# A change to a kernel

A Trainium2 kernel in Tile for eight cores. Each change is traced through the code before it is run; then its result is given, and at the end why.

## The inputs

From the reference program:

~~~python
D_MODEL = 1024
BATCH = 1
SEQ = 256
DEPTH = 2
D_MIX = D_MODEL
GLA_WIDTH = D_MODEL // 4
N_GLA_HEADS = 4
GLA_DV = GLA_WIDTH // N_GLA_HEADS
GLA_DK = GLA_DV // 2
GLA_Q = N_GLA_HEADS * GLA_DK
GLA_V = N_GLA_HEADS * GLA_DV
GLA_RANK = 16
GATE_TEMP = 16.0
GLA_CHUNK = 64
DIFF_WIDTH = D_MODEL // 2
DIFF_DQK = 64
N_DIFF_HEADS = DIFF_WIDTH // (2 * DIFF_DQK)
DIFF_DV = 2 * DIFF_DQK
DIFF_QK = N_DIFF_HEADS * 2 * DIFF_DQK
DIFF_V = N_DIFF_HEADS * DIFF_DV
Q_BLOCK = 128
NUM_BUCKETS = 32
MAX_DISTANCE = 128
CONV_CH = D_MODEL // 4
CONV_K = 31
D_FF = 2816
PLE_DIM = 256
NORM_EPS = 1e-6
IN_SPLIT_SIZES = (GLA_Q, GLA_Q, GLA_V, GLA_V, GLA_RANK, GLA_RANK,
                  DIFF_QK, DIFF_QK, DIFF_V, CONV_CH, CONV_CH)
D_IN = GLA_Q * 2 + GLA_V * 2 + GLA_RANK * 2 + DIFF_QK * 2 + DIFF_V + CONV_CH * 2
kernel_name = "hybrid_gla_diffattn_conformer_encoder"
~~~

The reference program's inputs, by name, type and shape, before any split over the cores:

~~~text
x: bfloat16 [1, 256, 1024]
p: bfloat16 [2, 1, 256, 256]
ffn1_norm: bfloat16 [2, 1024]
ffn1_w_gate: bfloat16 [2, 1024, 2816]
ffn1_w_up: bfloat16 [2, 1024, 2816]
ffn1_w_down: bfloat16 [2, 2816, 1024]
mix_norm: bfloat16 [2, 1024]
w_in: bfloat16 [2, 1024, 2848]
w_out: bfloat16 [2, 1024, 1024]
gla_gk_up_f: bfloat16 [2, 16, 128]
gla_gk_bias_f: bfloat16 [2, 128]
gla_gk_up_b: bfloat16 [2, 16, 128]
gla_gk_bias_b: bfloat16 [2, 128]
gla_out_norm: bfloat16 [2, 64]
diff_q_norm: bfloat16 [2, 64]
diff_k_norm: bfloat16 [2, 64]
diff_lambda: bfloat16 [2, 4, 64]
diff_out_norm: bfloat16 [2, 128]
rel_bias: bfloat16 [32, 4, 2]
conv_dw_w: bfloat16 [2, 31, 256]
conv_dw_b: bfloat16 [2, 256]
conv_norm_g: bfloat16 [2, 256]
conv_norm_b: bfloat16 [2, 256]
ffn2_norm: bfloat16 [2, 1024]
ffn2_w_gate: bfloat16 [2, 1024, 2816]
ffn2_w_up: bfloat16 [2, 1024, 2816]
ffn2_w_down: bfloat16 [2, 2816, 1024]
ple_norm: bfloat16 [2, 1024]
ple_w_gate: bfloat16 [2, 1024, 1024]
ple_w_proj: bfloat16 [2, 256, 1024]
~~~

## The kernel

This version passes the check below. Parts that the changes do not touch are left out, as marked.

~~~python
import math
import numpy as np
import ml_dtypes
import concourse.bass as bass
from concourse import mybir
BF = mybir.dt.bfloat16
F32 = mybir.dt.float32
A = mybir.AluOpType
F = mybir.ActivationFunctionType
AX = mybir.AxisListType
MESH = ("core_a", "core_b", "hbm")
HEAD = ("core_a", "core_b")
G8 = [list(range(8))]
EPS = 1e-6
def input_shard_spec():
    return {
        "x": (None, MESH, None),
        "p": (None, None, MESH, None),
        "ffn1_w_gate": (None, None, MESH),
        "ffn1_w_up": (None, None, MESH),
        "ffn1_w_down": (None, MESH, None),
        "ffn2_w_gate": (None, None, MESH),
# ... lines 23 to 30 left out
def _bucket(rel):
    n = np.abs(rel)
    q = np.log(np.maximum(n, 1).astype(np.float32) / np.float32(8)) / np.float32(math.log(16.0))
    large = 8 + (q.astype(np.float32) * np.float32(8)).astype(np.int32)
    large = np.minimum(large, 15)
    return (rel > 0).astype(np.int32) * 16 + np.where(n < 8, n, large)
def _bf(a):
    return np.ascontiguousarray(np.asarray(a, np.float32).astype(ml_dtypes.bfloat16))
def _constants():
    eye = np.eye(128)
    blk = np.kron(np.eye(2), np.ones((64, 64))) / 64
    rep = np.zeros((128, 128))
    for r in range(32):
        rep[r, r::32] = 1
    mats = np.concatenate(
        [eye, np.full((128, 128), 1 / 1024), np.full((128, 128), 1 / 128), blk, np.full((128, 128), 1 / 256), rep,
         eye - 1 / 256, np.full((128, 128), -1 / 256)], 1)
    oneh = np.zeros((32, 512))
    for i in range(511):
        oneh[_bucket(np.array(255 - i)), i] = 1
    tok = np.arange(256)
    dirs = np.zeros((4, 128, 528))
    part = np.arange(128)
    for i in range(4):
        d, odd = i % 2, i // 2
        for pr in range(2):
            j = 128 * pr + part
            dirs[i, :, 256 * pr:256 * pr + 256] = tok[None, :] >= j[:, None] if d == 0 else tok[None, :] <= j[:, None]
        sg = 1.0 - 2.0 * d
        dirs[i, part, 512 + part // 32 + d] = -sg / 16
        dirs[i, :, 517] = sg / 16
        dirs[i, :, 518] = (part % 32) // 16 == d
        dirs[i, d, 519] = 1
        dirs[i, :, 520 + odd] = 1
        dirs[i, :, 522] = -sg / 16
    return _bf(mats), _bf(oneh), _bf(dirs)
def kernel(tc, ins, outs):
    nc = tc.nc
    pid = nc.partition_id()
    head = pid // 2
    par = pid % 2
    c_mats, c_oneh, c_dirs = _constants()
    d_mats = nc.inline_tensor(c_mats, name="c_mats")
    d_oneh = nc.inline_tensor(c_oneh, name="c_oneh")
    d_dirs = nc.inline_tensor(c_dirs, name="c_dirs")
    d_bias = nc.dram_tensor("bias_scr", [2, 512], BF, kind="Internal")
    import contextlib
    with contextlib.ExitStack() as st:
        cp = st.enter_context(tc.sbuf_pool(name="cp", bufs=1))
        wf = st.enter_context(tc.sbuf_pool(name="wf", bufs=2))
        wm = st.enter_context(tc.sbuf_pool(name="wm", bufs=1))
        ap = st.enter_context(tc.sbuf_pool(name="ap", bufs=2))
        mp = st.enter_context(tc.sbuf_pool(name="mp", bufs=1))
        xp = st.enter_context(tc.sbuf_pool(name="xp", bufs=2))
        pw = st.enter_context(tc.psum_pool(name="pw", bufs=7))
        pj = st.enter_context(tc.psum_pool(name="pj", bufs=1))
        st.enter_context(tc.manual_schedule())
        _body(tc, nc, ins, outs, pid, head, par, cp, wf, wm, ap, mp, xp, pw, pj, d_mats, d_oneh, d_dirs, d_bias)
def _body(tc, nc, ins, outs, pid, head, par, cp, wf, wm, ap, mp, xp, pw, pj, d_mats, d_oneh, d_dirs, d_bias):
    V, S, T, P = nc.vector, nc.scalar, nc.tensor, nc.gpsimd
    mm = T.matmul
    def psum(name):
        return pw.tile([128, 512], F32, name=name, tag="ps")
    def raw(i):
        return i.ins if hasattr(i, "ins") else i
    def after(dma, inst):
        if inst is not None:
            tc.add_manual_dep(raw(dma), raw(inst).name,
                              mybir.DependencyInfo(mybir.DependencyClass.Sync, mybir.DependencyReason.DATA), reason="load slot")
    mats = cp.tile([128, 1024], BF, name="mats")
    xin = cp.tile([32, 1024], BF, name="xin")
    grow = cp.tile([48, 128], BF, name="grow")
    grow0 = cp.tile([16, 128], BF, name="grow0")
    gains = cp.tile([128, 4, 2, 8], BF, name="gains")
    relb = cp.tile([32, 2], BF, name="relb")
    oneh = cp.tile([32, 512], BF, name="oneh")
    nc.sync.dma_start(out=xin[:], in_=ins["x"][0, :, :])
    nc.sync.dma_start(out=mats[:, 0:256], in_=d_mats[:, 0:256])
    S.dma_start(out=grow0[:], in_=ins["ffn1_norm"].rearrange("l (b p) -> (l b) p", b=8))
    ident, o1024, o128, blk64, o256, rep, cen, ncen = (mats[:, 128 * i:128 * i + 128] for i in range(8))
    eps = cp.tile([128, 1], F32, name="eps")
    V.memset(eps[:], EPS)
    weights = {}
    def stage_ffn(l, which):
        wg = wf.tile([128, 8, 352], BF, name="wg", tag="wg")
        wu = wf.tile([128, 8, 352], BF, name="wu", tag="wu")
        wd = wf.tile([128, 3, 1024], BF, name="wd", tag="wd")
        weights[which, l] = (wg, wu, wd)
        def gu(t, k):
            src = ins[f"{which}_w_{k}"][l].rearrange("(b p) f -> p b f", b=8)
            return lambda g, eng=nc.sync: after(eng.dma_start(out=t[:], in_=src), g)
        def down(g, eng=nc.sync):
            src = ins[f"{which}_w_down"][l]
            after(eng.dma_start(out=wd[:, 0:2, :], in_=src[0:256, :].rearrange("(t p) f -> p t f", p=128)), g)
            after(eng.dma_start(out=wd[0:96, 2, :], in_=src[256:352, :]), g)
        return dict(g=gu(wg, "gate"), u=gu(wu, "up"), d=down)
    def stage_mix(l):
        w = ins["w_in"][l].rearrange("(b p) f -> p b f", b=8)
        wo = ins["w_out"][l]
        t = dict(
            gq=wm.tile([128, 8, 32], BF, name="w_gq"), gk=wm.tile([128, 8, 32], BF, name="w_gk"),
            low=wm.tile([128, 8, 32], BF, name="w_low"), go=wm.tile([128, 8, 256], BF, name="w_go"),
            dq=wm.tile([128, 8, 128], BF, name="w_dq"), dk=wm.tile([128, 8, 128], BF, name="w_dk"),
            v=wm.tile([128, 8, 192], BF, name="w_v"), cv=wm.tile([128, 8, 512], BF, name="w_cv"),
            od=wm.tile([128, 4, 1024], BF, name="w_od", tag="w_od"), og=wm.tile([128, 2, 1024], BF, name="w_og"),
            oc=wm.tile([128, 2, 1024], BF, name="w_oc"), gqr=wm.tile([128, 8, 4, 32], BF, name="w_gqr"))
        weights["mix", l] = t
        def ld(dst, src):
            return lambda g: after(nc.sync.dma_start(out=dst, in_=src), g)
        return dict(
            go=ld(t["go"][:], w[:, :, 512:768]),
            low=ld(t["low"][:], w[:, :, 768:800]),
            gq=ld(t["gq"][:], w[:, :, bass.ds(head * 32, 32)]),
            gk=ld(t["gk"][:], w[:, :, bass.ds(head * 32 + 128, 32)]),
            dk=ld(t["dk"][:], w[:, :, bass.ds(head * 128 + 1312, 128)]),
            dq=ld(t["dq"][:], w[:, :, bass.ds(head * 128 + 800, 128)]),
            v0=ld(t["v"][:, :, 0:64], w[:, :, bass.ds(head * 64 + 256, 64)]),
            v1=ld(t["v"][:, :, 64:192], w[:, :, bass.ds(head * 128 + 1824, 128)]),
            ca=ld(t["cv"][:, :, 0:256], w[:, :, 2336:2592]),
            cg=ld(t["cv"][:, :, 256:512], w[:, :, 2592:2848]),
            oc=ld(t["oc"][:], wo[768:1024, :].rearrange("(t p) f -> p t f", p=128)),
            od=ld(t["od"][:], wo[256:768, :].rearrange("(t p) f -> p t f", p=128)),
            og=ld(t["og"][:], wo[0:256, :].rearrange("(t p) f -> p t f", p=128)))
    def stage_ple(l):
        g = wm.tile([128, 8, 1024], BF, name="w_pg", tag="w_pg")
        q = wm.tile([128, 2, 1024], BF, name="w_pp")
        weights["ple", l] = (g, q)
        src = ins["ple_w_gate"][l].rearrange("(b p) f -> p b f", b=8)
        def piece(i):
            return lambda s: after(nc.sync.dma_start(out=g[:, 2 * i:2 * i + 2, :], in_=src[:, 2 * i:2 * i + 2, :]), s)
        out = {f"g{i}": piece(i) for i in range(4)}
        out["q"] = lambda s: after(nc.sync.dma_start(out=q[:], in_=ins["ple_w_proj"][l].rearrange("(b p) f -> p b f", b=2)), s)
        return out
    def run(st, keys, g=None):
        for k in keys.split():
            st[k](g)
    f1 = [None, None]
# ... lines 168 to 176 left out
    cw = cp.tile([68, 256], BF, name="cw")
    nrows = cp.tile([8, 128], BF, name="nrows")
    dirs = cp.tile([128, 528], BF, name="dirs")
    upr = cp.tile([32, 2, 32], BF, name="upr")
    brow = cp.tile([2, 2, 32], BF, name="brow")
    lamt = cp.tile([128, 2, 4, 64], BF, name="lamt")
    pin = cp.tile([32, 2, 256], BF, name="pin")
    tab = cp.tile([2, 512], BF, name="tab")
# ... lines 185 to 194 left out
    def mixer_params():
        d(out=mats[:, 256:1024], in_=d_mats[:, 256:1024])
        d(out=dirs[:], in_=d_dirs[bass.ds(pid % 4, 1), :, :].rearrange("o p f -> (o p) f"))
        d(out=upr[0:16, :, :], in_=ins["gla_gk_up_f"].rearrange("l r d -> r l d"))
        d(out=upr[16:32, :, :], in_=ins["gla_gk_up_b"].rearrange("l r d -> r l d"))
        d(out=brow[0:1, :, :], in_=ins["gla_gk_bias_f"][:, :].unsqueeze(0))
        d(out=brow[1:2, :, :], in_=ins["gla_gk_bias_b"][:, :].unsqueeze(0))
    def late_params():
        d(out=lamt[:], in_=ins["diff_lambda"][:, :, :].partition_broadcast(128))
        d(out=pin[:], in_=ins["p"][:, 0, :, :].rearrange("l t f -> t l f"))
    class Group:
        def __init__(self, outs):
            self.cm = tc.collective(replica_groups=G8, shared_outs=outs, sems=len(outs))
            self.cc = self.cm.__enter__()
            self.i = 0
        def close(self):
            self.cm.__exit__(None, None, None)
        def send(self, dst, src, **kw):
            sem = self.cc.sems[self.i]
            self.i += 1
            inc = self.cc.remote_dma_broadcast_einops(dst, src, remote_sem=sem, **kw)
            self.cc.wait_inc(sem, inc, acquire=[dst])
        def gather(self, dst, src):
            self.send(dst, src, repeat="R p f -> S p R f")
        def alltoall(self, dst, src):
            self.send(dst, src, rearrange="R p S f -> S p R f")
    scratch = pj.tile([128, 512], F32, name="scratch")
    junk = cp.tile([128, 512], BF, name="junk")
    V.memset(junk[:], 0.5)
    def warm(n):
        for _ in range(n):
            mm(scratch[:], junk[:, 0:128], junk[:], start=True, stop=True)
    def rstd_of(ss_ps, n, name, parts=128):
        ln = ap.tile([128, n], F32, name=name + "_ln")
        rs = ap.tile([128, n], F32, name=name + "_rs")
        S.activation(ln[0:parts, :], ss_ps, F.Ln, bias=eps[0:parts, :])
        S.activation(rs[0:parts, :], ln[0:parts, :], F.Exp, scale=-0.5)
        return rs
    def norm_front(x, gi, l, xg):
        sq = ap.tile([128, 8, 16], BF, name="n_sq")
        S.activation(sq[:], x[:], F.Square)
        V.tensor_tensor(out=xg[:], in0=x[:], in1=gains[:, gi, l, :].unsqueeze(2).to_broadcast([128, 8, 16]), op=A.mult)
        def rstd():
            ps = psum("n_ps")
            for b in range(8):
                mm(ps[:, 0:16], o1024, sq[:, b, :], start=b == 0, stop=b == 7)
            return rstd_of(ps[:, 0:16], 16, "n")
        return rstd
    def norm(x, gi, l, h_out):
        xg = ap.tile([128, 8, 16], F32, name="n_xg")
        rs = norm_front(x, gi, l, xg)()
        return V.tensor_tensor(out=h_out, in0=xg[:], in1=rs[:].unsqueeze(1).to_broadcast([128, 8, 16]), op=A.mult)
    def sigmoid(e, g):
        S.activation(e, g, F.Exp, scale=-1.0)
        S.activation(e, e, F.Ln, bias=1.0)
        S.activation(e, e, F.Exp, scale=-1.0)
    hT = cp.tile([128, 10, 8, 32], BF, name="hT")
    V.memset(hT[:, 0, :, :], 0.0)
# ... lines 253 to 255 left out
    class Ffn:
        def __init__(self, l, which, gi):
            self.l, self.gi = l, gi
            self.wg, self.wu, self.wd = weights[which, l]
            self.hF = [xp.tile([128, 8, 8, 16], BF, name=f"hF{s}") for s in range(2)]
            self.r = [xp.tile([128, 8, 128], BF, name=f"r{s}") for s in range(2)]
            self.acts = [None, None]
            self.silu = [None, None]
        def bufs(self):
            return [self.hF[0][:], self.hF[1][:], self.r[0][:], self.r[1][:]]
        def N(self, s, x, cc):
            h = ap.tile([128, 8, 16], BF, name=f"h{s}")
            i = norm(x, self.gi, self.l, h[:])
            cc.gather(self.hF[s][:].rearrange("p r b t -> p r (b t)"), h[:].rearrange("p b t -> p (b t)"))
            return i
        spans = ((0, 256, 128), (256, 352, 96))
        def project(self, w, ps, s, i, on_start=nothing):
            lo, hi, n = self.spans[i]
            for j in range(lo, hi, n):
                for b in range(8):
                    k = mm(ps[0:n, j - lo:j - lo + 128], w[:, b, j:j + n], self.hF[s][:, :, b, :], start=b == 0, stop=b == 7)
                    if j == 0 and b == 0:
                        on_start(k)
        def gate(self, s, on_start=nothing):
            gc, e = [], []
            for i in range(2):
# ... lines 282 to 284 left out
                gc.append(ap.tile([128, c], F32, name=f"f_gc{i}"))
                e.append(ap.tile([128, c], F32, name=f"f_e{i}"))
                V.tensor_scalar(out=gc[i][0:n, :], in0=ps[0:n, 0:c], scalar1=-43.0, scalar2=None, op0=A.max)
            for src, fn, kw in ((gc, F.Exp, dict(scale=-1.0)), (e, F.Ln, dict(bias=1.0)), (e, F.Exp, dict(scale=-1.0))):
                for i in range(2):
                    n = self.spans[i][2]
# ... lines 291 to 295 left out
        def up(self, s, on_start=nothing):
# ... lines 297 to 301 left out
            for i in range(2):
                n, c = self.spans[i][2], 256 >> i
                a = ap.tile([128, c], BF, name=f"f_a{i}")
# ... lines 305 to 308 left out
        def D(self, s, cc):
            y = xp.tile([128, 8, 8, 16], BF, name=f"y{s}")
            dn = [psum("f_pd") for _ in range(2)]
            for t, (a, n) in enumerate(self.acts[s]):
                for b in range(8):
                    mm(dn[b // 4][:, 128 * (b % 4):128 * (b % 4) + 128], self.wd[0:n, t, 128 * b:128 * b + 128], a,
                       start=t == 0 and b % 4 == 0, stop=t == 2, skip_group_check=True)
                    if t == 2 and b % 4 == 3:
                        dst = y[:, :, b - 3:b + 1, :].rearrange("p s b t -> p b s t")
                        src = dn[b // 4][:].rearrange("p (b s t) -> p b s t", b=4, s=8)
                        if b == 7:
                            last = S.copy(out=dst, in_=src)
                        else:
                            V.tensor_copy(out=dst, in_=src)
            cc.alltoall(self.r[s][:], y[:].rearrange("p s b t -> p s (b t)"))
            return last
        def U(self, s, x, on_sum=nothing):
            ps = psum("f_sum")
            for k in range(8):
                i = mm(ps[:, 0:128], ident, self.r[s][:, k, :], start=k == 0, stop=k == 7)
                if k == 0:
                    on_sum(i)
            xn = ap.tile([128, 8, 16], F32, name=f"x{s}")
            V.scalar_tensor_tensor(out=xn[:].rearrange("p b t -> p (b t)"), in0=ps[:, 0:128], scalar=0.5,
                                   in1=x[:].rearrange("p b t -> p (b t)"), op0=A.mult, op1=A.add)
            return xn
    ones2 = cp.tile([2, 256], BF, name="ones2")
    KZ = cp.tile([128, 4, 64], BF, name="KZ")
    ysend = cp.tile([128, 8, 48], BF, name="ysend")
    V.memset(ones2[:], 1.0)
    V.memset(KZ[:], 0.0)
    C = cp.tile([128, 257], F32, name="C")
    V.memset(C[:, 0:1], 0.0)
    V.memset(ysend[:], 0.0)
    warm(3)
    xh = [ap.tile([128, 8, 16], F32, name=f"x{s}") for s in range(2)]
    xps = pw.tile([128, 8, 32], BF, name="xps", tag="ps")
    for b in range(8):
        T.transpose(xps[:, b, :], xin[:, 128 * b:128 * b + 128], ident[0:32, 0:32])
    for s in range(2):
        V.tensor_copy(out=xh[s][:], in_=xps[:, :, 16 * s:16 * s + 16])
    gps = pw.tile([128, 16], BF, name="gps", tag="ps")
    T.transpose(gps[:], grow0[:], ident[0:16, 0:16])
    V.tensor_copy(out=gains[:, 0].rearrange("p l b -> p (l b)"), in_=gps[:])
    cwT = cp.tile([128, 2, 68], BF, name="cwT")
    cpar = cp.tile([128, 2, 6], F32, name="cpar")
    sg = cp.tile([128, 6], F32, name="sg")
    pT = cp.tile([128, 2, 2, 32], BF, name="pT")
    up = cp.tile([128, 2, 4, 32], BF, name="up")
    bias2 = cp.tile([2, 2, 4, 32], BF, name="bias2")
    bias = cp.tile([128, 2, 256], BF, name="bias")
    nlam = cp.tile([128, 2], F32, name="nlam")
    nT = cp.tile([128, 8], F32, name="nT")
    def setup_gains():
        ps = pw.tile([128, 48], BF, name="gps2", tag="ps")
        T.transpose(ps[:], grow[:], ident[0:48, 0:48])
        V.tensor_copy(out=gains[:, 1:4].rearrange("p i l b -> p (i l b)"), in_=ps[:])
    def setup_taps():
        ps = pw.tile([128, 2, 68], BF, name="cwps", tag="ps")
        for k in range(2):
            T.transpose(ps[:, k, :], cw[:, 128 * k:128 * k + 128], ident[0:68, 0:68])
        V.tensor_copy(out=cwT[:], in_=ps[:])
        V.tensor_copy(out=cpar[:], in_=ps[:, :, 62:68])
    def setup_bias():
        ps = psum("bps")
        mm(ps[0:2, 0:512], relb[:], oneh[:], start=True, stop=True)
        V.tensor_copy(out=tab[:], in_=ps[0:2, 0:512])
        d(out=d_bias[:, :], in_=tab[:])
    def setup_bias_read():
        for m in range(2):
            d(out=bias[:, m, :],
              in_=bass.AP(tensor=d_bias[:, :].tensor, offset=512 * m, ap=[[32, 8], [1, 16], [1, 256 + 16]])[:, :, bass.ds(par * 16, 256)])
    def setup_rest():
        V.tensor_copy(out=sg[:], in_=dirs[:, 517:523])
        ps = pw.tile([128, 8], BF, name="nps", tag="ps")
        T.transpose(ps[:], nrows[:], ident[0:8, 0:8])
        V.tensor_copy(out=nT[:], in_=ps[:])
        V.tensor_scalar(out=nT[:, 0:2], in0=nT[:, 0:2], scalar1=0.125, scalar2=None, op0=A.mult)
        for l in range(2):
            li = 0.8 - 0.6 * math.exp(-0.3 * l)
            V.tensor_scalar(out=nT[:, 6 + l:7 + l], in0=nT[:, 6 + l:7 + l], scalar1=1.0 - li, scalar2=None, op0=A.mult)
        ups = psum("ups")
        mm(ups[:, 0:64], rep[0:32, :], upr[:].rearrange("r l d -> r (l d)"), start=True, stop=True)
        for l in range(2):
            V.tensor_scalar(out=up[:, l, :, :], in0=ups[:, 32 * l:32 * l + 32].unsqueeze(1).to_broadcast([128, 4, 32]),
                            scalar1=sg[:, 1:2], scalar2=None, op0=A.mult)
            V.tensor_scalar(out=bias2[:, l, :, :], in0=brow[:, l, :].unsqueeze(1).to_broadcast([2, 4, 32]),
                            scalar1=sg[0:2, 2:3], scalar2=None, op0=A.mult)
    def setup_pT():
        pps = pw.tile([128, 2, 2, 32], BF, name="pps", tag="ps")
        for l in range(2):
            for kb in range(2):
                T.transpose(pps[:, l, kb, :], pin[:, l, 128 * kb:128 * kb + 128], ident[0:32, 0:32])
        V.tensor_copy(out=pT[:], in_=pps[:])
    def setup_lambda():
        lpr = cp.tile([128, 4, 64], F32, name="lpr")
        lsm = cp.tile([128, 4], F32, name="lsm")
        lv = lamt[:].rearrange("p l (a b) d -> p (l a) b d", b=2)
        V.tensor_tensor(out=lpr[:], in0=lv[:, :, 0, :], in1=lv[:, :, 1, :], op=A.mult)
        V.tensor_reduce(out=lsm[:], in_=lpr[:], axis=AX.X, op=A.add)
        S.activation(lsm[:], lsm[:], F.Exp)
        for l in range(2):
            li = 0.8 - 0.6 * math.exp(-0.3 * l)
            V.scalar_tensor_tensor(out=nlam[:, l:l + 1], in0=lsm[:, 2 * l + 1:2 * l + 2], scalar=-li, in1=lsm[:, 2 * l:2 * l + 1],
                                   op0=A.add, op1=A.subtract)
    class Diag:
        def __init__(self, l):
            self.l = l
            self.todo = [(k, t) for k in range(2) for t in range(0, 31, 2)]
            self.dg = wm.tile([128, 2, 31, 128], BF, name="diag")
        def build(self, n, eng=None):
            for _ in range(n):
                if self.todo:
                    k, t = self.todo.pop(0 if eng is None else -1)
                    m = min(2, 31 - t)
                    (eng or V).tensor_tensor(
                        out=self.dg[:, k, t:t + m, :], in0=ident.unsqueeze(1).to_broadcast([128, m, 128]),
                        in1=cwT[:, k, 31 * self.l + t:31 * self.l + t + m].unsqueeze(2).to_broadcast([128, m, 128]), op=A.mult)
    diag = [None, None]
    def mixer_norm(x, l, s, h):
        norm(x, 1, l, h[:, :, 16 * s:16 * s + 16])
    def mixer(x, h, l, on_wait=nothing, on_start=nothing, on_sent=nothing):
        w = weights["mix", l]
        dg = diag[l].dg
        yr = mp.tile([128, 8, 48], BF, name="yr")
# ... lines 434 to 436 left out
        z = zps[:, 0:256]
        mm(z, bias2[:, l, :, :].rearrange("p m d -> p (m d)"), ones2[:], start=True, stop=False)
        sc = [psum(f"m_s{m}") for m in range(2)]
        for m in range(2):
            mm(sc[m][:, 0:256], ident, bias[:, m, ::-1], start=True, stop=False)
        warm(6)
        on_wait()
        dps = psum("m_qk")
        for b in range(8):
            i = mm(dps[:, 256:384], w["dq"][:, b, :], hS[:, :, b, bass.ds(par * 16, 16)], start=b == 0, stop=b == 7)
            if b == 0:
                on_start(i)
        for b in range(8):
            mm(dps[:, 0:256], w["dk"][:, b, :], hS[:, :, b, :], start=b == 0, stop=b == 7)
        lps = psum("m_low")
        for i in range(2):
            for j in range(4):
                b = 2 * j + i
                mm(lps[32 * j:32 * j + 32, 0:256], w["low"][:, b, :], hS[:, :, b, :], start=i == 0, stop=i == 1,
                   tile_position=(0, 32 * j))
        sq = mp.tile([128, 384], BF, name="m_sq")
        S.activation(sq[:], dps[:, 0:384], F.Square)
        lowT = mp.tile([128, 256], BF, name="lowT")
        V.tensor_copy(out=lowT[:], in_=lps[:, 0:256])
        cps = [psum("m_cg"), psum("m_ca")]
        def conv_in(i):
            for b in range(8):
                mm(cps[1 - i // 2][:, 96 * (i % 2):96 * (i % 2) + 96], w["cv"][:, b, 128 * i:128 * i + 128], hT[:, bass.ds(pid, 3), b, :],
                   start=b == 0, stop=b == 7)
        conv_in(2)
        mm(z, up[:, l, :, :].rearrange("p m d -> p (m d)"), lowT[:], start=False, stop=True)
        sps = lps
        mm(sps[:, 0:384], blk64, sq[:], start=True, stop=True)
        conv_in(3)
        az = mp.tile([128, 256], F32, name="az")
        mz = mp.tile([128, 256], F32, name="mz")
        S.activation(az[:], z, F.Abs)
        V.tensor_scalar(out=mz[:], in0=z, scalar1=0.0, scalar2=None, op0=A.min)
        ln = mp.tile([128, 384], F32, name="m_ln")
        rs = mp.tile([128, 384], F32, name="m_rs")
        S.activation(ln[:], sps[:, 0:384], F.Ln, bias=eps[:])
        S.activation(az[:], az[:], F.Exp, scale=-1.0)
        S.activation(rs[:], ln[:], F.Exp, scale=-0.5)
        S.activation(az[:], az[:], F.Ln, bias=1.0)
        ce = mp.tile([128, 192], F32, name="c_e")
        kn = mp.tile([128, 256], BF, name="kn")
        qn = mp.tile([128, 128], BF, name="qn")
        V.scalar_tensor_tensor(out=qn[:], in0=dps[:, 256:384], scalar=nT[:, l:l + 1], in1=rs[:, 256:384], op0=A.mult, op1=A.mult)
        V.scalar_tensor_tensor(out=kn[:], in0=dps[:, 0:256], scalar=nT[:, 2 + l:3 + l], in1=rs[:, 0:256], op0=A.mult, op1=A.mult)
        V.tensor_tensor_scan(out=C[:, 1:257], data0=mz[:], data1=az[:], initial=0.0, op0=A.add, op1=A.subtract)
        c5 = mp.tile([128, 5], F32, name="c5")
        c0 = mp.tile([128, 1], F32, name="c0")
        V.scalar_tensor_tensor(out=c5[:], in0=C[:, 0:257:64], scalar=1.0, in1=dirs[:, 512:517], op0=A.mult, op1=A.mult, accum_out=c0[:])
        EQ = mp.tile([128, 256], F32, name="EQ")
        S.activation(EQ[:], C[:, bass.ds((pid + 1) % 2, 256)], F.Exp, scale=sg[:, 0:1], bias=c0[:])
        V.tensor_scalar(out=ce[:], in0=cps[0][:, 0:192], scalar1=-43.0, scalar2=None, op0=A.max)
        nc0 = mp.tile([128, 1], F32, name="nc0")
        V.tensor_scalar(out=nc0[:], in0=c0[:], scalar1=-1.0, scalar2=None, op0=A.mult)
        WK = mp.tile([128, 256], F32, name="WK")
        S.activation(WK[:], C[:, bass.ds((pid + 1) % 2, 256)], F.Exp, scale=sg[:, 5:6], bias=nc0[:])
        conv_in(0)
        conv_in(1)
        qps = psum("m_q")
        for b in range(8):
            mm(qps[:, 0:256], w["gqr"][:, b, :, :].rearrange("p m d -> p (m d)"), hS[:, :, b, :], start=b == 0, stop=b == 7)
        for m in range(2):
            g = slice(64 * m, 64 * m + 64)
            mm(sc[m][:, 0:256], qn[g, :], kn[g, :], start=False, stop=True)
        for b in range(8):
            for m in range(4):
                mm(qps[32 * m:32 * m + 32, 256:320], w["gk"][:, b, :], hS[:, 2 * m:2 * m + 2, b, :], start=b == 0, stop=b == 7,
                   tile_position=(0, 32 * m))
        vps = psum("m_v")
        def values(k):
            for b in range(8):
                for j in range(4):
                    mm(vps[32 * j:32 * j + 32, 192 * k:192 * k + 192], hS[:, 4 * k + j, b, :], w["v"][:, b, :],
                       start=b == 0, stop=b == 7, tile_position=(0, 32 * j))
        values(0)
        kps = psum("m_k")
        u = mp.tile([128, 2, 96], BF, name="u")
        def conv_taps(k):
            for t in range(31):
                mm(kps[:, 32 * k:32 * k + 32], dg[:, k, t, :], u[:, k, 17 + t:49 + t], start=t == 0, stop=t == 30)
        pr = mp.tile([128, 2, 256], BF, name="pr")
        nmx = mp.tile([128, 2], F32, name="nmx")
        den = mp.tile([128, 2], F32, name="den")
        dsm = mp.tile([128, 2, 128], BF, name="dsm")
        Q = mp.tile([128, 256], BF, name="Q")
        for m in range(2):
            V.tensor_reduce(out=nmx[:, m:m + 1], in_=sc[m][:, 0:256], axis=AX.X, op=A.max, negate=True)
            S.activation(pr[:, m, :], sc[m][:, 0:256], F.Exp, bias=nmx[:, m:m + 1], accum_out=den[:, m:m + 1])
        for m in range(4):
            g = slice(32 * m, 32 * m + 32)
            V.scalar_tensor_tensor(out=KZ[g, m, :], in0=qps[g, 256:320], scalar=32.0 ** -0.5, in1=WK[g, 64 * m:64 * m + 64],
                                   op0=A.mult, op1=A.mult)
        V.scalar_tensor_tensor(out=Q[:], in0=EQ[:], scalar=1.0, in1=qps[:, 0:256], op0=A.min, op1=A.mult)
        sigmoid(ce[:], ce[:])
        V.tensor_tensor(out=u[:].rearrange("p k t -> p (k t)"), in0=cps[1][:, 0:192], in1=ce[:], op=A.mult)
        values(1)
        vsb = mp.tile([128, 2, 192], BF, name="vsb")
        S.copy(out=vsb[:], in_=vps[:, 0:384].rearrange("p (k f) -> p k f", k=2))
        conv_taps(0)
        aps = [psum("m_A0"), psum("m_A1")]
        for k in range(2):
            mm(aps[k][:, 0:256], KZ[:, 2 * k:2 * k + 2, :].rearrange("p m c -> p (m c)"), Q[:], start=True, stop=True)
        V.reciprocal(den[:], den[:])
        V.tensor_scalar(out=dsm[:, 0, :], in0=ident, scalar1=den[:, 0:1], scalar2=None, op0=A.mult)
        V.tensor_scalar(out=dsm[:, 1, :], in0=ident, scalar1=den[:, 1:2], scalar2=nlam[:, l:l + 1], op0=A.mult, op1=A.mult)
        tps = psum("m_t")
        for k in range(2):
            for m in range(2):
                mm(tps[:, 128 * k:128 * k + 128], pr[:, m, 128 * k:128 * k + 128], dsm[:, m, :], start=m == 0, stop=m == 1)
        wT = mp.tile([128, 256], BF, name="wT")
        S.copy(out=wT[:], in_=tps[:, 0:256])
        ops = psum("m_o")
        At = mp.tile([128, 2, 256], BF, name="At")
        for k in range(2):
            V.tensor_tensor(out=At[:, k, :], in0=aps[k][:, 0:256], in1=dirs[:, 256 * k:256 * k + 256], op=A.mult)
            mm(ops[0:64, 0:256], vsb[:, k, 0:64], At[:, k, :], start=k == 0, stop=k == 1)
        ods = psum("m_od")
        for k in range(2):
            mm(ods[:, 0:128], vsb[:, k, 64:192], wT[:, 128 * k:128 * k + 128], start=k == 0, stop=k == 1)
        V.tensor_scalar(out=ysend[64:128, :, 16:48], in0=ops[0:64, 0:256].rearrange("p (s t) -> p s t", s=8),
                        scalar1=sg[0:64, 4:5], scalar2=None, op0=A.mult)
        S.activation(ysend[0:64, :, 16:48], ops[0:64, 0:256].rearrange("p (s t) -> p s t", s=8), F.Copy, scale=sg[0:64, 3:4])
        i = V.tensor_copy(out=ysend[:, :, 0:16], in_=ods[:, 0:128].rearrange("p (s t) -> p s t", s=8))
        on_sent(i)
        conv_taps(1)
        cc.alltoall(yr[:], ysend[:])
        cc.close()
        c = mp.tile([128, 2, 32], BF, name="c")
        lnps = psum("m_ln")
        xq = mp.tile([128, 64], BF, name="xq")
        V.tensor_tensor(out=c[:], in0=kps[:, 0:64].rearrange("p (k t) -> p k t", k=2),
                        in1=cpar[:, :, l].unsqueeze(2).to_broadcast([128, 2, 32]), op=A.add)
        gops = psum("m_go")
        for e in range(2):
            for b in range(8):
                mm(gops[:, 32 * e:32 * e + 32], w["go"][:, b, 128 * e:128 * e + 128], h[:, b, :], start=b == 0, stop=b == 7)
        for k in range(2):
            for k2 in range(2):
                mm(lnps[:, 32 * k:32 * k + 32], cen if k == k2 else ncen, c[:, k2, :], start=k2 == 0, stop=k2 == 1)
        S.activation(xq[:], lnps[:, 0:64], F.Square)
        for k in range(2):
            mm(lnps[:, 64:96], o256, xq[:, 32 * k:32 * k + 32], start=k == 0, stop=k == 1)
        gc = mp.tile([128, 2, 32], F32, name="go_c")
        gs = mp.tile([128, 2, 32], F32, name="go_s")
        yc0 = mp.tile([128, 2, 32], F32, name="yc0")
        ys = mp.tile([128, 2, 32], F32, name="y_s")
        V.tensor_scalar(out=gc[:], in0=gops[:, 0:64].rearrange("p (j t) -> p j t", j=2), scalar1=-43.0, scalar2=None, op0=A.max)
        S.activation(gs[:], gc[:], F.Exp, scale=-1.0)
        crs = rstd_of(lnps[:, 64:96], 32, "c")
        odq = mp.tile([128, 8, 16], BF, name="odq")
        S.activation(odq[:], yr[:, :, 0:16], F.Square)
        og = mp.tile([128, 2, 32], F32, name="og")
        V.tensor_reduce(out=og[:], in_=yr[:, :, 16:48].rearrange("p (j s) t -> p j t s", s=4), axis=AX.X, op=A.add)
        ogq = mp.tile([128, 2, 32], BF, name="ogq")
        V.tensor_tensor(out=ogq[:], in0=og[:], in1=og[:], op=A.mult)
        fps = psum("m_f")
        mm(fps[:, 0:128], o128, odq[:].rearrange("p r t -> p (r t)"), start=True, stop=True)
        mm(fps[:, 128:192], blk64, ogq[:].rearrange("p j t -> p (j t)"), start=True, stop=True)
        S.activation(gs[:], gs[:], F.Ln, bias=1.0)
        S.activation(gs[:], gs[:], F.Exp, scale=-1.0)
        for k in range(2):
            V.scalar_tensor_tensor(out=yc0[:, k, :], in0=lnps[:, 32 * k:32 * k + 32], scalar=cpar[:, k, 2 + l:3 + l], in1=crs[:], op0=A.mult, op1=A.mult)
        for k in range(2):
            V.tensor_scalar(out=yc0[:, k, :], in0=yc0[:, k, :], scalar1=cpar[:, k, 4 + l:5 + l], scalar2=-43.0, op0=A.add, op1=A.max)
        dr = rstd_of(fps[:, 0:192], 192, "d")
        sigmoid(ys[:], yc0[:])
        V.scalar_tensor_tensor(out=gs[:], in0=gc[:], scalar=nT[:, 4 + l:5 + l], in1=gs[:], op0=A.mult, op1=A.mult)
        V.tensor_tensor(out=og[:], in0=og[:], in1=gs[:], op=A.mult)
        yd = mp.tile([128, 4, 32], BF, name="yd")
        V.scalar_tensor_tensor(out=yd[:].rearrange("p e (d t) -> p (e d) t", d=2), in0=yr[:, :, 0:16], scalar=nT[:, 6 + l:7 + l],
                               in1=dr[:, 0:128].rearrange("p (r t) -> p r t", t=16), op0=A.mult, op1=A.mult)
        yg = mp.tile([128, 2, 32], BF, name="yg")
        V.tensor_tensor(out=yg[:].rearrange("p j t -> p (j t)"), in0=og[:].rearrange("p j t -> p (j t)"), in1=dr[:, 128:192], op=A.mult)
        yc = mp.tile([128, 2, 32], BF, name="yc")
        V.tensor_tensor(out=yc[:], in0=yc0[:], in1=ys[:], op=A.mult)
        wps = psum("m_w")
        parts = [("od", yd, e) for e in range(4)] + [("og", yg, e) for e in range(2)] + [("oc", yc, e) for e in range(2)]
        for i, (k, y, e) in enumerate(parts):
            for b in range(8):
                mm(wps[:, 32 * b:32 * b + 32], w[k][:, e, 128 * b:128 * b + 128], y[:, e, :], start=i == 0 and b == 0, stop=i == 7,
                   skip_group_check=True)
        xn = []
        for s in range(2):
            xn.append(ap.tile([128, 8, 16], F32, name=f"x{s}"))
            V.tensor_tensor(out=xn[s][:], in0=wps[:, 0:256].rearrange("p (b t) -> p b t", b=8)[:, :, 16 * s:16 * s + 16], in1=x[s][:], op=A.add)
        return xn
    def ple_proj(l):
        wp = weights["ple", l][1]
        pps = psum("p_p")
        for b in range(8):
            for k in range(2):
                mm(pps[:, 32 * b:32 * b + 32], wp[:, k, 128 * b:128 * b + 128], pT[:, l, k, :], start=k == 0, stop=k == 1)
        pv = mp.tile([128, 8, 32], F32, name="pv")
        S.copy(out=pv[:], in_=pps[:, 0:256].rearrange("p (b t) -> p b t", b=8))
        return pv
    def emit(s):
        tp = psum("o_t")
        for k in range(2):
            mm(tp[0:64, 128 * k:128 * k + 128], xb[s][:, k].rearrange("p j t -> p (j t)"), ident, start=True, stop=True)
        xo = mp.tile([64, 256], BF, name=f"xo{s}")
        V.tensor_copy(out=xo[:], in_=tp[0:64, 0:256])
        cc.gather(ot[:, s], xo[:])
        res = outs[0][0].rearrange("(r t) f -> t r f", t=32)[16 * s:16 * s + 16]
        for j in range(4):
            (nc.sync, S)[j % 2].dma_start(out=res[:, :, 256 * j:256 * j + 256], in_=ot[16 * j:16 * j + 16, s])
    class Ple:
        def __init__(self, l, s, x, pv):
            self.l, self.s, self.x, self.pv = l, s, x, pv
            self.xg = ap.tile([128, 8, 16], BF, name="p_xg")
            self.stats = norm_front(x, 3, l, self.xg)
        def gate(self, bs, on_start=nothing):
            self.ps = psum("p_g")
            wg = weights["ple", self.l][0]
            for b in bs:
                for k in range(8):
                    i = mm(self.ps[:, 16 * b:16 * b + 16], wg[:, k, 128 * b:128 * b + 128], self.xg[:, k, :], start=k == 0, stop=k == 7)
                    if b == 0 and k == 0:
                        on_start(i)
        def finish(self, out=None):
            gc = ap.tile([128, 8, 16], F32, name="p_gc")
            V.tensor_tensor(out=gc[:], in0=self.ps[:, 0:128].rearrange("p (b t) -> p b t", b=8),
                            in1=self.rs[:].unsqueeze(1).to_broadcast([128, 8, 16]), op=A.mult)
            g = ap.tile([128, 8, 16], F32, name="p_e")
            V.tensor_scalar(out=gc[:], in0=gc[:], scalar1=-43.0, scalar2=None, op0=A.max)
            sigmoid(g[:], gc[:])
            V.tensor_tensor(out=g[:], in0=self.pv[:, :, 16 * self.s:16 * self.s + 16], in1=g[:], op=A.mult)
            if out is None:
                xn = ap.tile([128, 8, 16], F32, name=f"x{self.s}")
# ... lines 669 to 672 left out
            V.tensor_tensor(out=out, in0=self.x[:].rearrange("p (j k) t -> p j k t", k=2),
                            in1=g[:].rearrange("p (j k) t -> p j k t", k=2), op=A.add)
            return xn
    def replicate_gq(l):
        w = weights["mix", l]
        P.tensor_copy(out=w["gqr"][:], in_=w["gq"][:].unsqueeze(2).to_broadcast([128, 8, 4, 32]))
    def first_ffn(l, ff, cc, x, on_gate, on_up, on_gate_b, on_up_b, on_down, mid=nothing, half=nothing, late=nothing):
# ... lines 680 to 695 left out
        h = ap.tile([128, 8, 32], BF, name="h_mix")
# ... lines 697 to 713 left out
    def half0():
        setup_gains()
        setup_bias()
        late_params()
        setup_bias_read()
    def down0(i):
        run(mx[0], "cg ca", i)
    def late0():
        setup_rest()
    x, h = first_ffn(0, ff, cc, xh, nothing, nothing, nothing, nothing, down0, mid=setup_taps, half=half0, late=late0)
    for l in range(2):
        f2[l] = stage_ffn(l, "ffn2")
        pl[l] = stage_ple(l)
        def start_mix(i, l=l):
            run(mx[l], "v0 v1 od go og oc", i)
        def sent_mix(i, l=l):
            run(f2[l], "g u", i)
        def wait_mix(l=l):
            if l == 0:
                setup_lambda()
            diag[l].build(32)
# ... lines 735 to 741 left out
        else:
            xb = [mp.tile([128, 2, 4, 16], BF, name=f"xb{s}") for s in range(2)]
            ot = wm.tile([128, 4, 1024], BF, name="ot", tag="w_od")[0:64, :, :].rearrange("p (s a) (c f) -> p s (a c) f", s=2, f=256)
# ... lines 745 to 756 left out
        def start_up(i):
            run(pl[l], "g3", i)
            if l == 0:
                run(f1[1], "g", i)
# ... lines 761 to 778 left out
        if l == 0:
# ... lines 780 to 782 left out
            x, h = first_ffn(1, nx, cc, [xa, xc], nothing, lambda i: run(mx[1], "low dq", i), lambda i: run(mx[1], "dk gq gk", i), nothing,
                             lambda i: run(mx[1], "cg ca", i), mid=lambda: nx.N(1, xc, cc))
    emit(1)
    cc.close()
~~~

## The check

Each version is built for the chip and then run in the instruction-level simulator with its race detector on. The run must end, and the outputs must be finite and agree with the reference within bounds. A version can fail by a data race, a semaphore race, a deadlock, NaN or inf, wrong values, a read of memory that it has not written, or a refusal by the build. The simulator fills memory that was never written with NaN and refuses most reads of bytes that still belong to an earlier tile. Tile gives a tile its slot at its first write; tiles of one tag take their slots in the order in which the code first writes them, while other ready work may be reordered; a deadlock over slots is found when the kernel is built.

## Change 1, to the kernel above

~~~diff
--- before.py
+++ after.py
@@ -56,13 +56,11 @@
         for pr in range(2):
             j = 128 * pr + part
             dirs[i, :, 256 * pr:256 * pr + 256] = tok[None, :] >= j[:, None] if d == 0 else tok[None, :] <= j[:, None]
-        sg = 1.0 - 2.0 * d
-        dirs[i, part, 512 + part // 32 + d] = -sg / 16
-        dirs[i, :, 517] = sg / 16
-        dirs[i, :, 518] = (part % 32) // 16 == d
-        dirs[i, d, 519] = 1
-        dirs[i, :, 520 + odd] = 1
-        dirs[i, :, 522] = -sg / 16
+        dirs[i, part, 512 + 2 * (part // 32 + d) + d] = -1 / 16
+        dirs[i, :, 522] = 1
+        dirs[i, :, 523] = (part % 32) // 16 == d
+        dirs[i, d, 524] = 1
+        dirs[i, :, 525 + odd] = 1
     return _bf(mats), _bf(oneh), _bf(dirs)
 def kernel(tc, ins, outs):
     nc = tc.nc
@@ -337,8 +335,8 @@
     ysend = cp.tile([128, 8, 48], BF, name="ysend")
     V.memset(ones2[:], 1.0)
     V.memset(KZ[:], 0.0)
-    C = cp.tile([128, 257], F32, name="C")
-    V.memset(C[:, 0:1], 0.0)
+    C = cp.tile([128, 320], F32, name="C")
+    V.memset(C[:], 0.0)
     V.memset(ysend[:], 0.0)
     warm(3)
     xh = [ap.tile([128, 8, 16], F32, name=f"x{s}") for s in range(2)]
@@ -352,7 +350,7 @@
     V.tensor_copy(out=gains[:, 0].rearrange("p l b -> p (l b)"), in_=gps[:])
     cwT = cp.tile([128, 2, 68], BF, name="cwT")
     cpar = cp.tile([128, 2, 6], F32, name="cpar")
-    sg = cp.tile([128, 6], F32, name="sg")
+    sg = cp.tile([128, 5], F32, name="sg")
     pT = cp.tile([128, 2, 2, 32], BF, name="pT")
     up = cp.tile([128, 2, 4, 32], BF, name="up")
     bias2 = cp.tile([2, 2, 4, 32], BF, name="bias2")
@@ -379,7 +377,7 @@
             d(out=bias[:, m, :],
               in_=bass.AP(tensor=d_bias[:, :].tensor, offset=512 * m, ap=[[32, 8], [1, 16], [1, 256 + 16]])[:, :, bass.ds(par * 16, 256)])
     def setup_rest():
-        V.tensor_copy(out=sg[:], in_=dirs[:, 517:523])
+        V.tensor_copy(out=sg[:], in_=dirs[:, 522:527])
         ps = pw.tile([128, 8], BF, name="nps", tag="ps")
         T.transpose(ps[:], nrows[:], ident[0:8, 0:8])
         V.tensor_copy(out=nT[:], in_=ps[:])
@@ -468,40 +466,44 @@
         sps = lps
         mm(sps[:, 0:384], blk64, sq[:], start=True, stop=True)
         conv_in(3)
+        conv_in(0)
+        conv_in(1)
         az = mp.tile([128, 256], F32, name="az")
         mz = mp.tile([128, 256], F32, name="mz")
         S.activation(az[:], z, F.Abs)
         V.tensor_scalar(out=mz[:], in0=z, scalar1=0.0, scalar2=None, op0=A.min)
+        ce = mp.tile([128, 192], F32, name="c_e")
+        V.tensor_scalar(out=ce[:], in0=cps[0][:, 0:192], scalar1=-43.0, scalar2=None, op0=A.max)
         ln = mp.tile([128, 384], F32, name="m_ln")
         rs = mp.tile([128, 384], F32, name="m_rs")
+        S.activation(az[:], az[:], F.Exp, scale=-1.0)
         S.activation(ln[:], sps[:, 0:384], F.Ln, bias=eps[:])
-        S.activation(az[:], az[:], F.Exp, scale=-1.0)
+        S.activation(az[:], az[:], F.Ln, bias=1.0)
         S.activation(rs[:], ln[:], F.Exp, scale=-0.5)
-        S.activation(az[:], az[:], F.Ln, bias=1.0)
-        ce = mp.tile([128, 192], F32, name="c_e")
+        S.activation(ce[:], ce[:], F.Exp, scale=-1.0)
+        S.activation(ce[:], ce[:], F.Ln, bias=1.0)
         kn = mp.tile([128, 256], BF, name="kn")
         qn = mp.tile([128, 128], BF, name="qn")
+        V.tensor_tensor_scan(out=C[:, bass.ds(1 + pid % 2, 256)], data0=mz[:], data1=az[:], initial=0.0, op0=A.add, op1=A.subtract)
+        c5 = mp.tile([128, 5, 2], F32, name="c5")
+        c0 = mp.tile([128, 1], F32, name="c0")
+        nc0 = mp.tile([128, 1], F32, name="nc0")
+        V.scalar_tensor_tensor(out=c5[:], in0=C[:].rearrange("p (a c) -> p a c", a=5)[:, :, 0:2], scalar=1.0,
+                               in1=dirs[:, 512:522].rearrange("p (a c) -> p a c", a=5), op0=A.mult, op1=A.mult, accum_out=c0[:])
+        V.tensor_scalar(out=nc0[:], in0=c0[:], scalar1=-1.0, scalar2=None, op0=A.mult)
+        EW = mp.tile([128, 2, 256], F32, name="EW")
+        S.activation(EW[:, 0, :], C[:, 1:257], F.Exp, scale=1.0 / 16, bias=c0[:])
+        S.activation(ce[:], ce[:], F.Exp, scale=-1.0)
+        S.activation(EW[:, 1, :], C[:, 1:257], F.Exp, scale=-1.0 / 16, bias=nc0[:])
+        EQ = EW[:, bass.ds(pid % 2, 1), :].rearrange("p o t -> p (o t)")
+        WK = EW[:, bass.ds((pid + 1) % 2, 1), :].rearrange("p o t -> p (o t)")
+        ca = mp.tile([128, 192], F32, name="c_a")
+        S.copy(out=ca[:], in_=cps[1][:, 0:192])
         V.scalar_tensor_tensor(out=qn[:], in0=dps[:, 256:384], scalar=nT[:, l:l + 1], in1=rs[:, 256:384], op0=A.mult, op1=A.mult)
         V.scalar_tensor_tensor(out=kn[:], in0=dps[:, 0:256], scalar=nT[:, 2 + l:3 + l], in1=rs[:, 0:256], op0=A.mult, op1=A.mult)
-        V.tensor_tensor_scan(out=C[:, 1:257], data0=mz[:], data1=az[:], initial=0.0, op0=A.add, op1=A.subtract)
-        c5 = mp.tile([128, 5], F32, name="c5")
-        c0 = mp.tile([128, 1], F32, name="c0")
-        V.scalar_tensor_tensor(out=c5[:], in0=C[:, 0:257:64], scalar=1.0, in1=dirs[:, 512:517], op0=A.mult, op1=A.mult, accum_out=c0[:])
-        EQ = mp.tile([128, 256], F32, name="EQ")
-        S.activation(EQ[:], C[:, bass.ds((pid + 1) % 2, 256)], F.Exp, scale=sg[:, 0:1], bias=c0[:])
-        V.tensor_scalar(out=ce[:], in0=cps[0][:, 0:192], scalar1=-43.0, scalar2=None, op0=A.max)
-        nc0 = mp.tile([128, 1], F32, name="nc0")
-        V.tensor_scalar(out=nc0[:], in0=c0[:], scalar1=-1.0, scalar2=None, op0=A.mult)
-        WK = mp.tile([128, 256], F32, name="WK")
-        S.activation(WK[:], C[:, bass.ds((pid + 1) % 2, 256)], F.Exp, scale=sg[:, 5:6], bias=nc0[:])
-        conv_in(0)
-        conv_in(1)
         qps = psum("m_q")
         for b in range(8):
             mm(qps[:, 0:256], w["gqr"][:, b, :, :].rearrange("p m d -> p (m d)"), hS[:, :, b, :], start=b == 0, stop=b == 7)
-        for m in range(2):
-            g = slice(64 * m, 64 * m + 64)
-            mm(sc[m][:, 0:256], qn[g, :], kn[g, :], start=False, stop=True)
         for b in range(8):
             for m in range(4):
                 mm(qps[32 * m:32 * m + 32, 256:320], w["gk"][:, b, :], hS[:, 2 * m:2 * m + 2, b, :], start=b == 0, stop=b == 7,
@@ -513,30 +515,35 @@
                     mm(vps[32 * j:32 * j + 32, 192 * k:192 * k + 192], hS[:, 4 * k + j, b, :], w["v"][:, b, :],
                        start=b == 0, stop=b == 7, tile_position=(0, 32 * j))
         values(0)
+        for m in range(2):
+            g = slice(64 * m, 64 * m + 64)
+            mm(sc[m][:, 0:256], qn[g, :], kn[g, :], start=False, stop=True)
+        values(1)
         kps = psum("m_k")
         u = mp.tile([128, 2, 96], BF, name="u")
-        def conv_taps(k):
-            for t in range(31):
+        def conv_taps(k, lo, hi):
+            for t in range(lo, hi):
                 mm(kps[:, 32 * k:32 * k + 32], dg[:, k, t, :], u[:, k, 17 + t:49 + t], start=t == 0, stop=t == 30)
+        P.tensor_tensor(out=u[:].rearrange("p k t -> p (k t)"), in0=ca[:], in1=ce[:], op=A.mult)
         pr = mp.tile([128, 2, 256], BF, name="pr")
         nmx = mp.tile([128, 2], F32, name="nmx")
         den = mp.tile([128, 2], F32, name="den")
         dsm = mp.tile([128, 2, 128], BF, name="dsm")
         Q = mp.tile([128, 256], BF, name="Q")
+        def keys(ms):
+            for m in ms:
+                g = slice(32 * m, 32 * m + 32)
+                V.scalar_tensor_tensor(out=KZ[g, m, :], in0=qps[g, 256:320], scalar=32.0 ** -0.5, in1=WK[g, 64 * m:64 * m + 64],
+                                       op0=A.mult, op1=A.mult)
+        keys((0, 1))
         for m in range(2):
             V.tensor_reduce(out=nmx[:, m:m + 1], in_=sc[m][:, 0:256], axis=AX.X, op=A.max, negate=True)
             S.activation(pr[:, m, :], sc[m][:, 0:256], F.Exp, bias=nmx[:, m:m + 1], accum_out=den[:, m:m + 1])
-        for m in range(4):
-            g = slice(32 * m, 32 * m + 32)
-            V.scalar_tensor_tensor(out=KZ[g, m, :], in0=qps[g, 256:320], scalar=32.0 ** -0.5, in1=WK[g, 64 * m:64 * m + 64],
-                                   op0=A.mult, op1=A.mult)
-        V.scalar_tensor_tensor(out=Q[:], in0=EQ[:], scalar=1.0, in1=qps[:, 0:256], op0=A.min, op1=A.mult)
-        sigmoid(ce[:], ce[:])
-        V.tensor_tensor(out=u[:].rearrange("p k t -> p (k t)"), in0=cps[1][:, 0:192], in1=ce[:], op=A.mult)
-        values(1)
+        keys((2, 3))
+        V.scalar_tensor_tensor(out=Q[:], in0=EQ, scalar=1.0, in1=qps[:, 0:256], op0=A.min, op1=A.mult)
         vsb = mp.tile([128, 2, 192], BF, name="vsb")
         S.copy(out=vsb[:], in_=vps[:, 0:384].rearrange("p (k f) -> p k f", k=2))
-        conv_taps(0)
+        conv_taps(0, 0, 24)
         aps = [psum("m_A0"), psum("m_A1")]
         for k in range(2):
             mm(aps[k][:, 0:256], KZ[:, 2 * k:2 * k + 2, :].rearrange("p m c -> p (m c)"), Q[:], start=True, stop=True)
@@ -547,6 +554,7 @@
         for k in range(2):
             for m in range(2):
                 mm(tps[:, 128 * k:128 * k + 128], pr[:, m, 128 * k:128 * k + 128], dsm[:, m, :], start=m == 0, stop=m == 1)
+        conv_taps(0, 24, 31)
         wT = mp.tile([128, 256], BF, name="wT")
         S.copy(out=wT[:], in_=tps[:, 0:256])
         ops = psum("m_o")
@@ -562,7 +570,7 @@
         S.activation(ysend[0:64, :, 16:48], ops[0:64, 0:256].rearrange("p (s t) -> p s t", s=8), F.Copy, scale=sg[0:64, 3:4])
         i = V.tensor_copy(out=ysend[:, :, 0:16], in_=ods[:, 0:128].rearrange("p (s t) -> p s t", s=8))
         on_sent(i)
-        conv_taps(1)
+        conv_taps(1, 0, 31)
         cc.alltoall(yr[:], ysend[:])
         cc.close()
         c = mp.tile([128, 2, 32], BF, name="c")
@@ -586,9 +594,9 @@
         ys = mp.tile([128, 2, 32], F32, name="y_s")
         V.tensor_scalar(out=gc[:], in0=gops[:, 0:64].rearrange("p (j t) -> p j t", j=2), scalar1=-43.0, scalar2=None, op0=A.max)
         S.activation(gs[:], gc[:], F.Exp, scale=-1.0)
-        crs = rstd_of(lnps[:, 64:96], 32, "c")
         odq = mp.tile([128, 8, 16], BF, name="odq")
         S.activation(odq[:], yr[:, :, 0:16], F.Square)
+        crs = rstd_of(lnps[:, 64:96], 32, "c")
         og = mp.tile([128, 2, 32], F32, name="og")
         V.tensor_reduce(out=og[:], in_=yr[:, :, 16:48].rearrange("p (j s) t -> p j t s", s=4), axis=AX.X, op=A.add)
         ogq = mp.tile([128, 2, 32], BF, name="ogq")
@@ -596,13 +604,16 @@
         fps = psum("m_f")
         mm(fps[:, 0:128], o128, odq[:].rearrange("p r t -> p (r t)"), start=True, stop=True)
         mm(fps[:, 128:192], blk64, ogq[:].rearrange("p j t -> p (j t)"), start=True, stop=True)
+        for k in range(2):
+            V.scalar_tensor_tensor(out=yc0[:, k, :], in0=lnps[:, 32 * k:32 * k + 32], scalar=cpar[:, k, 2 + l:3 + l], in1=crs[:], op0=A.mult, op1=A.mult)
+        for k in range(2):
+            V.tensor_scalar(out=yc0[:, k, :], in0=yc0[:, k, :], scalar1=cpar[:, k, 4 + l:5 + l], scalar2=-43.0, op0=A.add, op1=A.max)
+        dl = mp.tile([128, 192], F32, name="d_ln")
+        dr = mp.tile([128, 192], F32, name="d_rs")
         S.activation(gs[:], gs[:], F.Ln, bias=1.0)
+        S.activation(dl[:], fps[:, 0:192], F.Ln, bias=eps[:])
         S.activation(gs[:], gs[:], F.Exp, scale=-1.0)
-        for k in range(2):
-            V.scalar_tensor_tensor(out=yc0[:, k, :], in0=lnps[:, 32 * k:32 * k + 32], scalar=cpar[:, k, 2 + l:3 + l], in1=crs[:], op0=A.mult, op1=A.mult)
-        for k in range(2):
-            V.tensor_scalar(out=yc0[:, k, :], in0=yc0[:, k, :], scalar1=cpar[:, k, 4 + l:5 + l], scalar2=-43.0, op0=A.add, op1=A.max)
-        dr = rstd_of(fps[:, 0:192], 192, "d")
+        S.activation(dr[:], dl[:], F.Exp, scale=-0.5)
         sigmoid(ys[:], yc0[:])
         V.scalar_tensor_tensor(out=gs[:], in0=gc[:], scalar=nT[:, 4 + l:5 + l], in1=gs[:], op0=A.mult, op1=A.mult)
         V.tensor_tensor(out=og[:], in0=og[:], in1=gs[:], op=A.mult)
~~~

### Trace

1. Hunks in order.
 - `_constants`: columns 512-521 of `dirs` hold chunk selectors, 522-526 hold flags; width stays 528.
 - `C` grows from 257 to 320 fp32 and is memset whole.
 - `sg` shrinks to 5 columns, copied from `dirs[:, 522:527]`.
 - Mixer: `conv_in(0)`, `conv_in(1)` move up (bank `m_ca`); `ce` is built early; the scan writes at a runtime offset; `c5` becomes [128,5,2]; `EW` replaces `EQ`/`WK`; new `ca` tile.
 - Score matmuls (`m_s0`, `m_s1`) move behind `values(0)`; `values(1)` follows; `u` moves to GpSimd; `keys` splits the `KZ` writes.
 - `conv_taps` takes a range; channel block 0 is split 0-24 and 24-31.
 - Tail: `crs` moves behind `odq`; `yc0` moves up; `rstd_of(..., "d")` is inlined into `mp` tiles.

2. Constants. `512 + 2 * (part // 32 + d) + d` has minimum 512 and maximum, at block 3 with d=1, 512+8+1=521. Flags start at 522, so nothing overlaps. `sg` 0..4 are 1, rank mask, direction row, and the two parity flags, in the old positions: `sg[:, 1:2]`, `sg[0:2, 2:3]`, `sg[0:64, 3:4]` and `sg[0:64, 4:5]` keep their meaning. The old `sg[:, 5:6]` and `sg[:, 0:1]` readers in the printed code are removed.

3. Forward core, d=0. Let S_k be the prefix sum. The scan writes C[1:257], so C[k]=S_k, C[0]=0 from the memset. For block m the selector is a=m, c=0, giving C[64m] and c0=-S_{64m}/16. `EW[:, 0]` is exp((S_{t+1}-S_{64m})/16), the old `EQ`. `EW[:, 1]` uses the negated scale and `nc0`, the old `WK`. `bass.ds(pid % 2, 1)` picks 0 for EQ and `bass.ds((pid + 1) % 2, 1)` picks 1 for WK. Column 257 is memset zero times zero selector, finite.

4. Backward core, d=1. The scan writes C[2:258], so C[1+k]=S_k and C[1]=0. The selector a=m+1, c=1 reads C[64(m+1)+1]=S_{64(m+1)}; block 3 reads C[257]=S_256, inside the written range. c0 is -S_end/16. `EW[:, 0]` reads C[1:257]=S_0..S_255 and is exp((S_t-S_end)/16). The old WK had scale +1/16 on C[0:256] and bias -S_end/16: equal. EQ is `EW[:, 1]`, picked by pid%2=1. The suspicion of a swapped pair closes on `(pid + 1) % 2`.

5. View bounds: 5*64=320, so `rearrange("p (a c) -> p a c", a=5)[:, :, 0:2]` ends at column 257. All of C is written by the new memset, so no NaN enters. On layer 1 the same core rewrites the same columns; C[0] or C[1] stays zero. The widest runtime write is 2+256=258, within 320. The accumulator adds ten products along the free dimensions, one nonzero selector each.

6. Does ordering hold for a runtime-offset write? The scan writes `C` on VectorE; c5 reads it on VectorE and ScalarE reads C[:, 1:257]. All name the tile, and semaphores are Tile's. Runtime offsets were already used on the reading side; the possible range 1..257 overlaps every later read. `WK[g, 64*m:64*m+64]` slices an AP of 256 columns: the last is 192:256. `(o t)` merges a count-1 dimension.

7. Convolution gate. `conv_in(2)`, `conv_in(3)` fill `cps[0]`; `conv_in(0)`, `conv_in(1)` fill `cps[1]`. `ce` reads `cps[0]` after both, then Exp, Ln(+1), Exp: `sigmoid` unrolled. GpSimd multiplies `ca` by `ce`. The Trainium skill, page on PSUM, says GpSimd cannot reach PSUM; `S.copy(out=ca[:], in_=cps[1][:, 0:192])` puts the operand in SBUF first, so it is legal. The tap matmuls wait on `u` through the tile.

8. GpSimd queue: could `u` sit behind an earlier Pool instruction that itself waits for the convolution taps? `replicate_gq` of this layer only needs the `gq` load. Whether a Pool `diag` build of layer 1 is issued before this mixer lies in lines left out; no printed line shows one.

9. PSUM slots, 7 of tag `ps`. First-write order: z, s0, s1, qk, low, cg, ca, q, v, then k. Seven are live once ca is written. `m_q` needs one: z is free after `az` Abs and `mz`, both depending only on earlier PE work. `m_v` comes with s0 and s1 still open, since their scores now follow `values(0)`. If `m_v` had to take s0's slot, PE would wait on `pr`, which waits on scores queued behind: a cycle. Is it tied to s0? Tile allocates from a pool of free slots. Others need nothing behind `values(0)`: qk frees after `sq`, `qn`, `kn`; low after `lowT` and `ln`; cg after `ce`; ca after the copy. All these are coded before `values(0)`. A strictly rotating allocator would fail here, but free-slot allocation gives a slot. This remains the main risk.

10. Slots after that. `m_k` takes another freed slot. `m_A0`, `m_A1`, `m_t`, `m_o`, `m_od` can use s0/s1 after `pr`, remaining freed ones, q after `Q` and `keys`, v after `vsb`. kps is held until `c`, as before. At A0/A1, live are q, v, k plus two: five of seven. With t: six until q and v go; o and od find the q and v slots after `Q` and `vsb`, neither waiting on later PE work. No cycle.

11. Accumulation. Each tile is a full 2 KiB bank. `start=t == 0` occurs only at t=0 of each block; taps 24-30 continue with `start=False`, and only other banks were started meanwhile. `conv_taps(1, 0, 31)` clears kps bits after block 0 has ended, and the Trainium skill says data is kept. Scores still add onto the bias group; `values(1)` starts only after `values(0)` finished its quadrants.

12. Softmax and keys. Scores read `qn`, `kn`, whose writes depend on `rs` only; `pr` follows. `keys((0,1))` and `keys((2,3))` write all four KZ blocks before the A matmuls. `qps` is complete before they run, since Tile makes the `keys` reads wait for its matmuls.

13. Tail. `yc0` reads `crs`, now issued before it, and lnps columns 0:64. `dl` reads fps 0:192, both matmuls written; `dr` is exp(-0.5 ln), the same formula. `dl`/`dr` are `mp` tiles with new names there; the `ap` tiles of those names are gone. EW adds nothing over EQ plus WK; `ca` adds 768 B. Small growth.

14. Weighing. Arithmetic matches on both parities, and all new bytes are written before being read. The riskiest point is `m_v` being first written while s0 and s1 are open; the reads freeing qk, low, cg and ca, all ahead of it, close that under free-slot allocation. The forecast is a pass, with a slot deadlock as the alternative.

Verdict before the run: it passes the check (chance of passing: 71 in 100).

### Result

The version passed the check.

## Why change 1 passed

A near version read memory that it had not written, or went out of bounds:

~~~text
concourse.bass_interp.WorkerFailure: Worker process crashed during simulation: 1 (exit code 1), 2 (exit code 1), 3 (exit code 1), 4 (exit code 1), 5 (exit code 1), 6 (exit code 1), 7 (exit code 1), 8 (exit code 1)
Worker 1 raised RuntimeError: Attempt to read data for psum tensor m_ca_682 (id: 33) accessed memory that's potentially conflicting with
- f_pg_395 (line 91, id: 12)
- n_ps_589 (line 91, 
~~~

From that version to this one:

~~~diff
--- before.py
+++ after.py
@@ -467,4 +467,6 @@
         mm(sps[:, 0:384], blk64, sq[:], start=True, stop=True)
         conv_in(3)
+        conv_in(0)
+        conv_in(1)
         az = mp.tile([128, 256], F32, name="az")
         mz = mp.tile([128, 256], F32, name="mz")
@@ -500,6 +502,4 @@
         V.scalar_tensor_tensor(out=qn[:], in0=dps[:, 256:384], scalar=nT[:, l:l + 1], in1=rs[:, 256:384], op0=A.mult, op1=A.mult)
         V.scalar_tensor_tensor(out=kn[:], in0=dps[:, 0:256], scalar=nT[:, 2 + l:3 + l], in1=rs[:, 0:256], op0=A.mult, op1=A.mult)
-        conv_in(0)
-        conv_in(1)
         qps = psum("m_q")
         for b in range(8):
~~~

The place that could most easily have broken is the new `S.copy(out=ca[:], in_=cps[1][:, 0:192])`. Its source `m_ca` is filled only by `conv_in(0)` and `conv_in(1)`, because `cps[1 - i // 2]` is `cps[1]` for i = 0 and 1.

In the near version those two calls stood after `kn`, below the copy. The copy therefore came first in code order, so Tile had no earlier write to make it wait for, and `m_ca`'s bytes still belonged to earlier tiles. The message says so: a read of `m_ca_682` conflicts with `f_pg_395` and `n_ps_589`. It does not name the reading instruction, but this copy is the only read of `cps[1]`: the mixer is printed whole from the line that makes `cps`.

In the passing version both calls follow `conv_in(3)`, ahead of the copy, so the write comes first and the read waits for it. Before the change, `cps[1]` was read only by the `u` product, which stood after both calls.

The rule comes from the check and the message: most reads of bytes still belonging to an earlier tile are refused, this one among them. The order of writer and reader in the code decides.

On a chip. No chip run of this version is shown, and a pass in the simulator leaves that open.

The trace in hindsight. Step 7 came nearest: it named the writers and the copy, but never set their order; step 14's "all new bytes are written before being read" asserts it.

Step 8, "only needs the `gq` load": `w_gqr` sits in `wm` with `bufs=1`, so layer 1's copy also waits for layer 0's `gqr` reads; its Pool `diag` doubt rested on left-out lines.

Step 10, "live are q, v, k plus two: five": the last reads of `qps` and `vps` are coded above `aps`, so code order leaves k plus two, three.

Step 12, "depend on `rs` only": `qn` and `kn` also read `dps` and `nT`.

Step 13, "Small growth": `d_ln` and `d_rs`, 768 B each, leave `ap` with `bufs=2` for `mp` with `bufs=1`. If each name has its own slots, that saves 1,536 B a partition, more than the 1,040 B that `ca`, `C` and `c5` add.

The pass settles steps 8 and 9: no deadlock, although `m_v` is written with `m_s0` and `m_s1` open.

To carry over. When a new copy of a PSUM tile is placed early in a reordered kernel, check that every matmul call whose result the copy reads stands above the copy in the code, since a read placed before its first write is tied to no writer.
